# A change to a kernel

A Trainium2 kernel in Tile. Each change is traced through the code before it is run; then its result is given, and at the end why.

## The inputs

From the reference program:

~~~python
D_MODEL = 1024
BATCH = 1
SEQ = 256
DEPTH = 1
DEC_BATCH = 1
DEC_SEQ = 2048
PAST_LEN = 512
GRID_W = 64
MIX_W = D_MODEL
GROUP_W = MIX_W // 4
N_IN_BLOCKS = 10
D_FF = 4 * D_MODEL
EPS = 1e-6
F_MIN = 1e-30
ADA_CHUNKS = 6
CONV_K = 31
CONV_PAD = CONV_K // 2
GM_CHUNK = 128
GM_HEADS = 4
GM_HD = GROUP_W // GM_HEADS
HG_HEADS = 4
HG_DK = GROUP_W // HG_HEADS
HG_CHUNK = 64
S5_IN = 16
S5_GROUPS = GROUP_W // S5_IN
S5_P = 64
POS_BASE = 10000.0
kernel_name = 'hybrid_diffusion_ctx_prefix_step'
_first_inputs = setup_inputs
_narrow_inputs = setup_inputs
~~~

The reference program's inputs, by name, type and shape:

~~~text
x_prompt: float32 [1, 256, 1024]
x_sample: float32 [1, 2048, 1024]
state_hgrn: float32 [1, 1, 2, 4, 64, 64]
state_s5_re: float32 [1, 1, 2, 16, 64]
state_s5_im: float32 [1, 1, 2, 16, 64]
c: float32 [1, 1024]
c_ctx: float32 [1024]
norm1_g: float32 [1, 1024]
norm2_g: float32 [1, 1024]
ada_w: float32 [1, 1024, 6144]
ada_b: float32 [1, 6144]
w_in: float32 [1, 1024, 2560]
conv_w: float32 [1, 31, 256]
conv_b: float32 [1, 256]
conv_ln_g: float32 [1, 256]
conv_ln_b: float32 [1, 256]
gmlp_norm_g: float32 [1, 256]
gmlp_ws: float32 [1, 4, 128, 128]
gmlp_bs: float32 [1, 4, 128]
hgrn_lb_logits: float32 [2, 1, 256]
hgrn_norm_g: float32 [1, 256]
s5_a_re: float32 [1, 2, 16, 64]
s5_a_im: float32 [1, 2, 16, 64]
s5_log_dt: float32 [1, 2, 16]
s5_b_re: float32 [1, 2, 16, 64, 16]
s5_b_im: float32 [1, 2, 16, 64, 16]
s5_c_re: float32 [1, 2, 16, 16, 64]
s5_c_im: float32 [1, 2, 16, 16, 64]
s5_d: float32 [1, 256]
s5_glu_w: float32 [1, 256, 256]
s5_glu_b: float32 [1, 256]
w_out: float32 [1, 1024, 1024]
mlp_w1: float32 [1, 1024, 4096]
mlp_w2: float32 [1, 4096, 1024]
final_norm_g: float32 [1024]
~~~

## The kernel

This version passes the check below. Parts that the changes do not touch are left out, as marked.

~~~python
import math
from contextlib import ExitStack
import numpy as np
import concourse.bass as bass
import concourse.tile as tile
from concourse import mybir
from concourse._compat import with_exitstack
F32 = mybir.dt.float32
F32R = mybir.dt.float32r
I32 = mybir.dt.int32
AF = mybir.ActivationFunctionType
ALU = mybir.AluOpType
AX = mybir.AxisListType
PSUM = bass.MemoryType.PSUM
DRAM = bass.MemoryType.DRAM
D_MODEL = 1024
GW = 256
GRID_W = 64
EPS = 1e-6
F_MIN = 1e-30
CONV_K = 31
PAD = 15
HEADS = 4
DK = 64
S5G = 16
S5L = 8
CTX = 256
LAT = 2048
TOK = CTX + LAT
JC = CTX // S5L
JL = LAT // S5L
J = JC + JL
CH = 128
NCH = TOK // CH
TWO_PI = 2.0 * math.pi
BLOCKS = [(0, 256, 0)] + [(256 + 512 * i, 512, 1) for i in range(4)]
DEFER = (1, 3)
AHEAD = 2
X0 = 3132
ROT = ((0, 1, 2, 3), (0, 1))
P1_ORDER = [1, 2, 3, 4, 0]
class Carve:
    def __init__(self, tile_):
        self.t, self.end, self.tags, self.n = tile_, 0, {}, {}
    def tile(self, shape, dt, tag, name, bufs=1):
        size = int(np.prod(shape[1:]))
        if tag not in self.tags:
            self.tags[tag] = (self.end, size)
            self.end += size * bufs
        at, most = self.tags[tag]
        i = self.n[tag] = (self.n.get(tag, -1) + 1) % bufs
        assert size <= most and self.end <= self.t.shape[1]
        v = self.t[:, at + i * most:at + i * most + size]
        if len(shape) > 2:
            v = v.rearrange("p (a b) -> p a b", a=shape[1])
        return v
@with_exitstack
def trunk_kernel(ctx, tc, I, O):
    nc = tc.nc
    V, A, G, PE, SP = nc.vector, nc.scalar, nc.gpsimd, nc.tensor, nc.sync
    dram = ctx.enter_context(tc.tile_pool(name="dram", bufs=1, space=DRAM))
    cst = ctx.enter_context(tc.tile_pool(name="cst", bufs=1))
    wts = ctx.enter_context(tc.tile_pool(name="wts", bufs=1))
    act = ctx.enter_context(tc.tile_pool(name="act", bufs=1))
    psums = {}
    uid = [0]
    def nm(s):
        uid[0] += 1
        return f"{s}_{uid[0]}"
    def pg():
        return psums["g"].tile([128, 512], F32, tag="pg", name=nm("pg"))
    def pa():
        return psums["a"].tile([128, 512], F32, tag="pa", name=nm("pa"))
    def pb():
        return psums["b"].tile([128, 512], F32, tag="pb", name=nm("pb"))
    def pdd():
        return psums["d"].tile([128, 512], F32, tag="pd", name=nm("pd"))
    def psc():
        return psums["s"].tile([128, 1024], F32, tag="ps", name=nm("psc"))
    def f32(ap):
        return ap.bitcast(F32)
    def const(name, shape, src, dt=F32, pool=None, q=None):
        t = (pool or cst).tile(shape, dt, tag=name, name=name)
        (q or SP).dma_start(t, src)
        return t
    s5p = cst.tile([128, 3, 16], F32, tag="s5p", name="s5p")
    A.dma_start(s5p, I["s5_par"])
    cond = const("cond", [128, 8, 2], I["cond"], q=A)
    adab = const("adab", [128, 48], I["ada_b"], q=A)
    n1g = const("n1g", [128, 8], I["norm1_g"], q=A)
    sel = const("sel", [128, 2], I["sel"], q=A)
    lbl = const("lbl", [128, 4], I["hgrn_lb_logits"], q=A)
    ident = const("ident", [128, 128], I["ident"], q=A)
    ones = cst.tile([128, 128], F32, tag="ones", name="ones")
    V.memset(ones, 1.0)
    hones = cst.tile([128, 128], F32, tag="hones", name="hones")
    G.memset(hones, 0.0)
    G.memset(hones[0:64, 0:64], 1.0)
    G.memset(hones[64:128, 64:128], 1.0)
    hind = cst.tile([128, 2], F32, tag="hind", name="hind")
    V.tensor_copy(hind, hones[:, 0:128:64])
    epsb = cst.tile([128, 1], F32, tag="epsb", name="epsb")
    V.memset(epsb, EPS)
    lb = cst.tile([128, 4], F32, tag="lb", name="lb")
    omlb = cst.tile([128, 4], F32, tag="omlb", name="omlb")
    lbt = cst.tile([128, 4], F32, tag="lbt", name="lbt")
    def lower_bounds():
        V.tensor_tensor(lb, lbl, lbl, ALU.subtract)
        A.activation(lb, lb, AF.Exp)
        V.reciprocal(lbt, lb)
        V.tensor_tensor(lb, lb, lbt, ALU.mult)
        V.tensor_tensor(lb, lb, lb, ALU.subtract)
        V.tensor_scalar(omlb, lb, -1.0, 1.0, ALU.mult, ALU.add)
    nlo = [0]
    def wtile():
        return wts.tile([128, 2, 1024], F32R, tag="whl", name=nm("whl"), bufs=4)
    def split_unit(raw, pool_only, w=1024, every=3, t=None):
        t = t or wtile()
        hi, lo = t[:, 0, :], t[:, 1, :]
        A.activation(hi[:, :w], raw[:, :w], AF.Copy)
        nlo[0] += 1
        if pool_only or nlo[0] % every == 0:
            for h_ in (slice(0, 512), slice(512, w)):
                G.tensor_tensor(lo[:, h_], raw[:, h_], f32(hi[:, h_]), ALU.subtract)
        else:
            V.tensor_tensor(lo[:, :w], raw[:, :w], f32(hi[:, :w]), ALU.subtract)
        return hi, lo
    def load_unit(src, pool_only=True, every=3):
        raw = wts.tile([128, 1024], F32, tag="wraw", name=nm("wraw"), bufs=3)
        SP.dma_start(raw, src)
        return split_unit(raw, pool_only, every=every)
    kept = {}
    def kept_unit(name, i, pool_only=True, every=3, keep=True):
        t = wtile()
        if (name, i) in kept:
            SP.dma_start(f32(t), f32(kept[name, i]))
            return t[:, 0, :], t[:, 1, :]
        raw = wts.tile([128, 1024], F32, tag="wraw", name=nm("wraw"), bufs=3)
        SP.dma_start(raw, I[name][i])
        split_unit(raw, pool_only, every=every, t=t)
        kept[name, i] = dt_(f"{name}_hl{i}", [128, 2, 1024], F32R)
        SP.dma_start(f32(kept[name, i]), f32(t))
        return t[:, 0, :], t[:, 1, :]
    def gemm_cm(ps, n, unit, hs, ts=None):
        ts = ts or slice(0, n)
        hi, lo = unit
        for k in range(8):
            wh, wl = hi[:, k * 128:(k + 1) * 128], lo[:, k * 128:(k + 1) * 128]
            xh, xl = hs[k]
            PE.matmul(ps[:, :n], wh, xh[:, ts], start=k == 0, stop=False)
            PE.matmul(ps[:, :n], wh, xl[:, ts], start=False, stop=False)
            PE.matmul(ps[:, :n], wl, xh[:, ts], start=False, stop=k == 7)
    csil = cst.tile([128, 8, 2], F32, tag="csil", name="csil")
    A.activation(csil, cond, AF.Sigmoid)
    V.tensor_tensor(csil, csil, cond, ALU.mult)
    adaT = cst.tile([128, 48, 2], F32, tag="adaT", name="adaT")
    gs1 = cst.tile([128, 2, 8], F32, tag="gs1", name="gs1")
    gs2 = cst.tile([128, 2, 8], F32, tag="gs2", name="gs2")
    def dt_(name, shape, dt=F32):
        return dram.tile(shape, dt, tag=name, name=name)
    NB = len(BLOCKS)
    hD = [dt_(f"hD{b}", [2, 128, 8, BLOCKS[b][1]], F32R) for b in range(NB)]
    mixD = [dt_(f"mixD{b}", [128, 8, BLOCKS[b][1]]) for b in range(NB)]
    qD = [dt_(f"qD{b}", [128, 4, BLOCKS[b][1]]) for b in range(NB)]
    oD = [dt_(f"oD{b}", [128, 2, BLOCKS[b][1]]) for b in range(NB)]
    uD = [dt_(f"uD{b}", [128, 2, BLOCKS[b][1]]) for b in range(NB)]
    s5uD = [dt_("s5uDc", [CTX, GW]), dt_("s5uDl", [LAT, GW])]
    s5yD = [dt_("s5yDc", [CTX, GW]), dt_("s5yDl", [LAT, GW])]
    phcD = dt_("phcD", [128, 1024])
    smD = dt_("smD", [128, 72 * 16])
    kdD = dt_("kdD", [16, S5G, 15, 16])
    tabD = dt_("tabD", [S5G, 128, 640])
    def xblock(pool, b, bufs=1, w=None, halves=1, engs=None, pos=False):
        t0, n, _ = BLOCKS[b]
        x8 = pool.tile([128, 8, w or n], F32, tag="x8", name=nm("x8"), bufs=bufs)
        for h_ in range(halves):
            ks = slice(h_ * 8 // halves, (h_ + 1) * 8 // halves)
            SP.dma_start(x8[:, ks, :n], I["xT"][:, t0:t0 + n].rearrange("(k p) t -> p k t", p=128)[:, ks])
            if pos and h_ == 0:
                SP.dma_start(posr, I["pos_r"])
                SP.dma_start(posc, I["pos_c"])
        if b > 0:
            r0 = (t0 - CTX) // GRID_W
            nr = n // GRID_W
            for k in range(8):
                v = x8[:, k, :n].rearrange("p (r c) -> p r c", c=GRID_W)
                if k < 4:
                    p_ = posr[:, k, r0:r0 + nr].unsqueeze(2).to_broadcast([128, nr, GRID_W])
                else:
                    p_ = posc[:, k - 4, :].unsqueeze(1).to_broadcast([128, nr, GRID_W])
                (engs or (G, V))[k % len(engs or (G, V))].tensor_tensor(v, v, p_, ALU.add)
        return x8
    def rms_rstd(pool, x8, n, eng=None, ps=None, cols=False):
        acc = None
        for k in range(8):
            sq = pool.tile([128, x8.shape[2]], F32, tag="sq", name=nm("sq"), bufs=2)
            A.activation(sq[:, :n], x8[:, k, :n], AF.Square)
            if acc is None:
                acc = sq
            else:
                (eng or G).tensor_tensor(acc[:, :n], acc[:, :n], sq[:, :n], ALU.add)
        ps = ps or pa()
        if cols:
            return rstd_cols(acc, n, 1.0 / D_MODEL, ps)
        PE.matmul(ps[:, :n], ones, acc[:, :n], start=True, stop=True)
        return rstd_of(ps, n, 1.0 / D_MODEL)
    def rstd_sums(sq, n, ps, heads=1):
        ind = hind if heads > 1 else ones[:, 0:1]
        for i in range(n // 128):
            PE.matmul(ps[:, i * heads:(i + 1) * heads], sq[:, i * 128:(i + 1) * 128], ind, start=True, stop=True)
    def rstd_rows(n, scale, ps, heads=1, in_place=False, sums=None):
        m = n // 128
        r = act.tile([128, 8], F32, tag="rcol", name=nm("rcol"), bufs=2)[:, :m * heads]
        A.activation(r, ps[:, :m * heads] if sums is None else sums, AF.Sqrt, bias=epsb, scale=scale)
        V.reciprocal(r, r)
        for i in range(m):
            for h in range(heads):
                w = 128 // heads
                PE.matmul(ps[h * w:(h + 1) * w, i * 128:(i + 1) * 128],
                          r[:, i * heads + h:i * heads + h + 1].to_broadcast([128, w]), ident, start=True, stop=True)
        if in_place:
            return ps
        rstd = act.tile([128, 512], F32, tag="rstd", name=nm("rstd"), bufs=2)
        A.activation(rstd[:, :n], ps[:, :n], AF.Copy)
        return rstd
    def rstd_cols(sq, n, scale, ps, heads=1, in_place=False):
        rstd_sums(sq, n, ps, heads=heads)
        return rstd_rows(n, scale, ps, heads, in_place)
    def rstd_of(ps, n, scale, in_place=False):
        A.activation(ps[:, :n], ps[:, :n], AF.Sqrt, bias=epsb, scale=scale)
        rstd = ps if in_place else act.tile([128, 512], F32, tag="rstd", name=nm("rstd"), bufs=2)
        V.reciprocal(rstd[:, :n], ps[:, :n])
        return rstd
    def hl(pool, w=512):
        hi = pool.tile([128, w], F32R, tag="hi", name=nm("hi"))
        lo = pool.tile([128, w], F32R, tag="lo", name=nm("lo"))
        return hi, lo
    def modulate1(pool, hpool, x8, n, rstd, gain, shift, k, w=512, t=None):
        if t is None:
            t = pool.tile([128, w], F32, tag="hm", name=nm("hm"), bufs=2)
        V.scalar_tensor_tensor(t[:, :n], x8[:, k, :n], gain[:, k:k + 1], rstd[:, :n], ALU.mult, ALU.mult)
        hi, lo = hl(hpool, w)
        A.activation(hi[:, :n], t[:, :n], AF.Identity, bias=shift[:, k:k + 1])
        V.scalar_tensor_tensor(lo[:, :n], t[:, :n], shift[:, k:k + 1], f32(hi[:, :n]), ALU.add, ALU.subtract)
        return hi, lo
    def modulate(pool, hpool, x8, n, rstd, gain, shift, w=512, hms=None):
        return [modulate1(pool, hpool, x8, n, rstd, gain, shift, k, w, hms and hms[k % 2]) for k in range(8)]
    rt8 = cst.tile([128, 16], F32, tag="rt8", name="rt8")
    def s5_pack(pk):
        cut = lambda o, k: pk[:, 16 * o:16 * o + 16 * k]
        pw = {q: (cut(2 + i, 1), cut(3 + i, 1)) for i, q in ((0, 1), (2, 2), (4, 4))}
        pb = [cut(8 + 16 * i, 16).rearrange("p (g n) -> p g n", g=16) for i in range(2)]
        pc = [cut(40 + 16 * i, 16).rearrange("p (g n) -> p g n", g=16) for i in range(2)]
        return cut(0, 1), cut(1, 1), pw, pb, pc
    def cmul(eng, o, a, b, tmp):
        eng.tensor_tensor(o[0], a[0], b[0], ALU.mult)
        eng.tensor_tensor(tmp, a[1], b[1], ALU.mult)
        eng.tensor_tensor(o[0], o[0], tmp, ALU.subtract)
        eng.tensor_tensor(o[1], a[0], b[1], ALU.mult)
        eng.tensor_tensor(tmp, a[1], b[0], ALU.mult)
        eng.tensor_tensor(o[1], o[1], tmp, ALU.add)
    def s5_small(sp):
        def sm(tag, shape=(128, 16)):
            return sp.tile(list(shape), F32, tag=tag, name=nm(tag))
        are, aim, ldt = (s5p[:, i, :] for i in range(3))
        pk = sm("pk", (128, 72 * 16))
        cfr, cfi, pw, pb, pc = s5_pack(pk)
        def tt(o, a, b, op):
            V.tensor_tensor(o, a, b, op)
# ... lines 270 to 288 left out
        MAGIC = 12582912.0
# ... lines 290 to 292 left out
        def reduce_angle(r, th, kk):
            V.tensor_scalar(kk, th, 1.0 / TWO_PI, MAGIC, ALU.mult, ALU.add)
            V.tensor_scalar(kk, kk, MAGIC, None, ALU.subtract)
            V.scalar_tensor_tensor(r, kk, -C1, th, ALU.mult, ALU.add)
            V.scalar_tensor_tensor(r, kk, -C2, r, ALU.mult, ALU.add)
            V.scalar_tensor_tensor(r, kk, -C3, r, ALU.mult, ALU.add)
            V.tensor_scalar(r, r, 3.1415925, -3.1415925, ALU.min, ALU.max)
        def sincos(si, co, cm1, r):
            A.activation(si, r, AF.Sin)
            A.activation(cm1, r, AF.Sin, scale=0.5)
            V.scalar_tensor_tensor(cm1, cm1, -2.0, cm1, ALU.mult, ALU.mult)
            V.tensor_scalar(co, cm1, 1.0, None, ALU.add)
# ... lines 305 to 330 left out
        def csq(o, a):
            tt(o[0], a[0], a[0], ALU.mult)
            tt(t1, a[1], a[1], ALU.mult)
            tt(o[0], o[0], t1, ALU.subtract)
            V.scalar_tensor_tensor(o[1], a[0], 2.0, a[1], ALU.mult, ALU.mult)
# ... lines 336 to 355 left out
    def s5_tables(sp, scr, small):
        def sm(tag, shape=(128, 16)):
            return sp.tile(list(shape), F32, tag=tag, name=nm(tag))
# ... lines 359 to 383 left out
        def cm(o, a, br, bi, g_, n):
            t = [sm(x, (128, 512))[:, :2 * g_ * n].rearrange("p (r g n) -> p r g n", r=2, n=n) for x in ("tA", "tB")]
            for t_, b_ in zip(t, (br, bi)):
                V.tensor_tensor(t_, a, b_.unsqueeze(1).unsqueeze(3).to_broadcast([128, 2, g_, n]), ALU.mult)
            V.tensor_tensor(o[:, 0], t[0][:, 0], t[1][:, 1], ALU.subtract)
            V.tensor_tensor(o[:, 1], t[0][:, 1], t[1][:, 0], ALU.add)
        for q in range(4):
# ... lines 391 to 403 left out
            for ri in range(2):
# ... lines 405 to 407 left out
                ps = psums["t" if q < 2 else "u"].tile([128, 512], F32, tag="pt", name=nm("pt"))
# ... lines 409 to 422 left out
                for ri in range(2):
                    V.tensor_scalar(bz[lo_:hi_, ri, :, o_:o_ + 16], t[lo_:hi_, ri, 0:4, 0:16],
                                    -1.0 if ri else 1.0, None, ALU.mult)
            ks = sm("ks", (64, 4, 8, 16))
            ps = psums["t" if q < 2 else "u"].tile([128, 512], F32, tag="pt", name=nm("pt"))
            for j in range(4):
                for ri in range(2):
                    PE.matmul(ps[0:96, j * 128:(j + 1) * 128], bz[:, ri, j, :], t[:, ri, 4 + j, 0:128],
                              start=ri == 0, stop=ri == 1)
            pv = ps.rearrange("p (g d c) -> p g d c", g=4, d=8)
            A.activation(ks[0:16], pv[0:16], AF.Copy)
            A.activation(ks[32:48], pv[32:48, :, ::-1, :], AF.Copy)
            V.tensor_tensor(k0[:, gs, :], k0[:, gs, :], pv[64:80, :, 0, :], ALU.add)
            SP.dma_start(kdD[:, gs, 8:15, :], ks[0:16, :, 1:8, :])
            SP.dma_start(kdD[:, gs, 0:7, :], ks[32:48, :, 0:7, :])
            SP.dma_start(kdD[:, gs, 7, :], k0[:, gs, :])
    def s5_kernels():
        for s in range(8):
            SP.dma_start(tabD[:, 16 * s:16 * s + 16, 0:128].rearrange("g c f -> c g f"),
                         kdD[:, :, 7 - s:15 - s, :].rearrange("c g d o -> c g (d o)"))
    def ada_late(ap_):
        c32 = cond32(ap_)
        for q in range(16):
            aws = []
            for r in range(2):
                aw = ap_.tile([128, 4, 256], F32, tag="awt", name=nm("awt"), bufs=2)
                SP.dma_start(aw, I["ada_w1"][q, :, 4 * r:4 * r + 4, :])
                aws.append(aw)
            ada_unit(pb(), aws, c32, ap_, slice(16 + 2 * q, 18 + 2 * q), A)
            if q == 11:
                for c in range(2):
                    V.scalar_tensor_tensor(gs2[:, c, :], adaT[:, 32:40, c], 1.0, n2g, ALU.add, ALU.mult)
            yield
    tot = cst.tile([128, 4, NCH], F32, tag="tot", name="tot")
    def pass1_save(b, hs):
        n = BLOCKS[b][1]
        if b != P1_ORDER[-1]:
            for k in range(8):
                SP.dma_start(f32(hD[b][0, :, k, :]), f32(hs[k][0][:, :n]))
                SP.dma_start(f32(hD[b][1, :, k, :]), f32(hs[k][1][:, :n]))
    def pass1_h(b, xp, hp, pre):
        t0, n, c = BLOCKS[b]
        x8, rstd = pre
        hs = modulate(xp, hp, x8, n, rstd, gs1[:, c, :], adaT[:, 0:8, c])
        pass1_save(b, hs)
        return hs
    def pass1_x(b, xp):
        x8 = xblock(xp, b, w=512, halves=4)
        return x8, rms_rstd(xp, x8, BLOCKS[b][1], V)
    def gemm_tm(ps, w, xs, wh, wl, first, last):
        xh, xl = xs
        PE.matmul(ps[:, :w], xh, wh, start=first, stop=False)
        PE.matmul(ps[:, :w], xl, wh, start=False, stop=False)
        PE.matmul(ps[:, :w], xh, wl, start=False, stop=last)
    def t_out(b, i, ps, vt, p1):
        A.activation(vt[:, i, :], ps[:, 0:256], AF.Copy)
        st = p1.tile([128, 256], F32, tag="st", name=nm("st"), bufs=2)
        A.activation(st, ps[:, 256:512], AF.Copy)
        r0 = BLOCKS[b][0] + i * 128
        dst = s5uD[0][r0:r0 + 128, :] if b == 0 else s5uD[1][r0 - CTX:r0 - CTX + 128, :]
        SP.dma_start(dst, st)
    def vt_tile(p1):
        return p1.tile([128, 4, 256], F32, tag="vt", name=nm("vt"), bufs=2)
    def q_out(b, ps, p1):
        n = BLOCKS[b][1]
        qn = p1.tile([128, 512], F32, tag="qn", name=nm("qn"))
        A.activation(qn[:, :n], ps[:, :n], AF.Sigmoid)
        V.tensor_tensor(qn[:, :n], ps[:, :n], qn[:, :n], ALU.mult)
        return qn
    def f_tile(p1):
        return p1.tile([128, 1024], F32, tag="f", name=nm("f"), bufs=2)
    def f_out(b, h, ps, f):
        n = BLOCKS[b][1]
        v = f[:, (h % 2) * n:(h % 2 + 1) * n]
        A.activation(v, ps[:, :n], AF.Sigmoid)
        A.activation(v, v, AF.Identity, bias=lb[:, h:h + 1], scale=omlb[:, h:h + 1])
    def pass1_t(b, hs, p1):
        us = [kept_unit("w_p1t", i) for i in range(4)]
        vt = vt_tile(p1)
        for i in range(BLOCKS[b][1] // CH):
            ps = pg()
            for k in range(8):
                wh, wl = (x[:, (k % 2) * 512:(k % 2) * 512 + 512] for x in us[k // 2])
                gemm_tm(ps, 512, [x[:, i * 128:(i + 1) * 128] for x in hs[k]], wh, wl, k == 0, k == 7)
            t_out(b, i, ps, vt, p1)
        return vt
    def pass1_g(b, pair, hs, p1):
        n = BLOCKS[b][1]
        ps = pg()
        gemm_cm(ps, n, kept_unit("w_p1c", 3 * pair), hs)
        qn = q_out(b, ps, p1)
        f = f_tile(p1)
        for hh in range(2):
            ps = pg()
            gemm_cm(ps, n, kept_unit("w_p1c", 3 * pair + 1 + hh), hs)
            f_out(b, 2 * pair + hh, ps, f)
        return qn, f
    def cond32(rpool):
        c32 = rpool.tile([128, 8, 32], F32, tag="c32", name=nm("c32"))
        G.memset(c32, 0.0)
        G.tensor_copy(c32[:, :, 0:2], csil)
        return c32
    def ada_unit(pt, aws, c32, rpool, blocks, eng=None):
        for r in range(2):
            for j in range(4):
                PE.matmul(pt[32 * j:32 * j + 32, 0:256], c32[:, 4 * r + j, :], aws[r][:, j, :],
                          start=r == 0, stop=r == 1)
        row = rpool.tile([128, 256], F32, tag="row", name=nm("row"))
        A.activation(row, pt[:, 0:256], AF.Copy)
        for j in range(2):
            PE.matmul(pt[:, 256 + 2 * j:258 + 2 * j], row[:, j * 128:(j + 1) * 128], sel, start=True, stop=True)
        if eng is A:
            for j, o in enumerate(range(blocks.start, blocks.stop)):
                A.activation(adaT[:, o, :], pt[:, 256 + 2 * j:258 + 2 * j], AF.Identity, bias=adab[:, o:o + 1])
            return
        V.tensor_tensor(adaT[:, blocks, :], pt[:, 256:260].rearrange("p (j c) -> p j c", j=2),
                        adab[:, blocks].unsqueeze(2).to_broadcast([128, 2, 2]), ALU.add)
    def first_block(b, adap, xp, hp, p1):
        t0, n, c = BLOCKS[b]
        m = n // CH
        w = 512 + 2 * 128
        def load(k):
            aw = adap.tile([128, 8, 256], F32, tag="aw", name=nm("aw"), bufs=2)
            SP.dma_start(aw, I["ada_w0"][k])
            raw = wts.tile([128, 1024], F32, tag="wraw", name=nm("wraw"), bufs=3)
            SP.dma_start(raw[:, 0:512], I["w_p1t"][k // 2][:, (k % 2) * 512:(k % 2) * 512 + 512])
            SP.dma_start(raw[:, 512:w].rearrange("p (u f) -> p u f", u=2),
                         I["w_p1c"][0:2, :, k * 128:(k + 1) * 128].rearrange("u p f -> p u f"))
            return aw, raw
        c32 = cond32(adap)
        x8 = xblock(xp, b, w=512, halves=4, engs=(V, G, V), pos=True)
        loads = [load(k) for k in range(4)]
        yield
        ps = pg()
        for k in range(0, 8, 2):
            sq = [xp.tile([128, 512], F32, tag=tag, name=nm("sq"), bufs=2) for tag in ("sq", "hm")]
            for i in range(2):
                A.activation(sq[i][:, :n], x8[:, k + i, :n], AF.Square)
            V.tensor_tensor(sq[0][:, :n], sq[0][:, :n], sq[1][:, :n], ALU.add)
            PE.matmul(ps[:, :n], ones, sq[0][:, :n], start=k == 0, stop=k == 6)
        rstd = rstd_of(ps, n, 1.0 / D_MODEL)
        yield
        pts, pcs = None, None
        hs, ws_ = [], []
        def ready(k):
            aw, raw = loads[k]
            ada_unit(pa(), (aw[:, 0:4], aw[:, 4:8]), c32, adap, slice(k, k + 9, 8))
            V.scalar_tensor_tensor(gs1[:, :, k], adaT[:, 8 + k, :], 1.0, n1g[:, k:k + 1].to_broadcast([128, 2]),
                                   ALU.add, ALU.mult)
            hs.append(modulate1(xp, hp, x8, n, rstd, gs1[:, c, :], adaT[:, 0:8, c], k))
            ws_.append(split_unit(raw, True, w))
        ready(0)
        for k in range(8):
            if k < 7:
                ready(k + 1)
            hi, lo = ws_[k]
            if k == 0:
                pts = [psums["w"].tile([128, 512], F32, tag="pw", name=nm("pw")) for _ in range(m - 1)] + [pg()]
                pcs = [pg(), pg()]
            for i in range(m):
                gemm_tm(pts[i], 512, [x[:, i * 128:(i + 1) * 128] for x in hs[k]], hi[:, 0:512], lo[:, 0:512],
                        k == 0, k == 7)
            for i in range(2):
                ws = slice(512 + 128 * i, 640 + 128 * i)
                PE.matmul(pcs[i][:, :n], hi[:, ws], hs[k][0][:, :n], start=k == 0, stop=False)
                PE.matmul(pcs[i][:, :n], hi[:, ws], hs[k][1][:, :n], start=False, stop=False)
                PE.matmul(pcs[i][:, :n], lo[:, ws], hs[k][0][:, :n], start=False, stop=k == 7)
            if k + 4 < 8:
                loads.append(load(k + 4))
        state0.append((b, pts, pcs, hs, p1))
    state0 = []
    def first_out():
        b, pts, pcs, hs, p1 = state0[0]
        m, n = len(pts), BLOCKS[b][1]
        pass1_save(b, hs)
        vt = vt_tile(p1)
        qn = q_out(b, pcs[0], p1)
        f = f_tile(p1)
        f_out(b, 0, pcs[1], f)
        for i in (m - 1,) + tuple(range(m - 1)):
            t_out(b, i, pts[i], vt, p1)
        ps = pg()
        gemm_cm(ps, n, kept_unit("w_p1c", 2), hs)
        f_out(b, 1, ps, f)
        first.extend((hs, vt, (qn, f)))
    first = []
    def hgrn_local(b, pair, qn, f, vt, p1, qz, Sx, masks_):
        t0, n, c = BLOCKS[b]
        n2 = 2 * n
        m = n // CH
        m2 = 2 * m
        c0 = t0 // CH
        def w(tag):
            return p1.tile([128, 1024], F32, tag=tag, name=nm(tag), bufs=2)
        kt, q, at = w("kt"), w("q"), w("at")
        f = f[:, :n2]
        for hh in range(2):
# ... lines 620 to 623 left out
        al = p1.tile([128, 256], F32, tag="al", name=nm("al"), bufs=2)
        def score(sc, i, z, c, x):
            for j in range(128 // c):
                s_, t_ = (slice(i * 128 + c * r, i * 128 + c * r + c) for r in (j, j ^ x))
                PE.matmul(sc[c * j:c * j + c, c * i:c * i + c], kt[:, s_], z[:, t_], start=True, stop=True)
        def blocks(sc, c):
            return sc[:, :c * m2].rearrange("p (m t) -> p m t", t=c)
# ... lines 631 to 637 left out
        tnx = p1.tile([128, 768], F32, tag="tnx", name=nm("tnx"), bufs=2)
        a3 = at[:, :n2].rearrange("p (m t) -> p m t", t=128)
        for lv in range(7):
            cs = 1 << lv
            mm = n2 // (2 * cs)
            def v4(t, lo_, hi_, half):
                return t[lo_:hi_, :n2].rearrange("p (m two c) -> p m two c", two=2, c=cs)[:, :, half, :]
            tv = tcur.rearrange("p (m two) -> p m two", two=2)
            def tb(lo_, hi_, half):
                return tv[lo_:hi_, :, half:half + 1].to_broadcast([64, mm, cs])
            if lv < len(qz):
                z = qz[lv]
            else:
                z = p1.tile([128, 1024], F32, tag="qzr", name=nm("qzr"), bufs=2)
# ... lines 652 to 657 left out
            for hh in range(2):
                for i in range(hh * m, hh * m + m):
                    score(sc, i, z, max(32, cs), lv >= 5)
                hs_ = slice(hh * hm, hh * hm + hm)
                for eng, lo_, hi_, half in ((V, 0, 64, 0), (G, 64, 128, 1)):
# ... lines 663 to 665 left out
            V.tensor_tensor(v4(q, 64, 128, 0), v4(q, 64, 128, 0), tb(64, 128, 1), ALU.mult)
            if lv == 6:
                V.tensor_tensor(tot[:, 2 * pair:2 * pair + 2, c0:c0 + m],
                                tv[:, :, 0].rearrange("p (h m) -> p h m", h=2),
                                tv[:, :, 1].rearrange("p (h m) -> p h m", h=2), ALU.mult)
            else:
                nxt = tnx[:, 512 * (lv % 2):512 * (lv % 2) + mm]
                V.tensor_tensor(nxt, tv[:, :, 0], tv[:, :, 1], ALU.mult)
                tcur = nxt
            if lv >= 5:
                for o_ in range(0, 128, cs):
                    x_ = o_ ^ cs
                    A.activation(a3[o_:o_ + cs, :, x_:x_ + cs], blocks(sc, cs)[o_:o_ + cs], AF.Copy)
            else:
                V.copy_predicated(blocks(al, 32), masks_[:, lv, :].unsqueeze(1).to_broadcast([128, m2, 32]),
                                  blocks(sc, 32))
            if lv == 4:
                for o_ in range(0, 128, 32):
                    A.activation(a3[o_:o_ + 32, :, o_:o_ + 32], blocks(al, 32)[o_:o_ + 32], AF.Copy)
# ... lines 685 to 691 left out
        for i in range(m):
            for hh in range(2):
                h = 2 * pair + hh
                PE.matmul(po[hh * 64:hh * 64 + 64, i * 128:i * 128 + 128], vt[:, i, h * 64:h * 64 + 64],
                          at[:, hh * n + i * 128:hh * n + i * 128 + 128], start=True, stop=True)
        ol = at
        A.activation(ol[:, :n], po[:, :n], AF.Copy)
        SP.dma_start(oD[b][:, pair, :], ol[:, :n])
        for hh in range(2):
            h = 2 * pair + hh
            for i in range(m):
                o_ = 512 + (hh * m + i) * 64
                PE.matmul(po[:, o_:o_ + 64], kt[:, hh * n + i * 128:hh * n + i * 128 + 128],
                          vt[:, i, h * 64:h * 64 + 64], start=True, stop=True)
        pd = po[:, 512:512 + m2 * 64].rearrange("p (h m v) -> p h m v", h=2, v=64)
        St, i0 = (Sx[0], 0) if b == 0 else (Sx[1], c0 - CTX // CH)
# ... lines 708 to 731 left out
    def s5_io(sp):
        s0 = sp.tile([128, 2, 16], F32, tag="s0", name="s0")
        SP.dma_start(s0[:, 0, :], I["state_s5_re"])
        SP.dma_start(s0[:, 1, :], I["state_s5_im"])
        return s0
    def s5_ctx(sp, phc, rtc):
        def w(tag):
            return sp.tile([128, 16, JC], F32, tag=tag, name=nm(tag))
        u = w("u")
        pu = pdd()
        for q in range(4):
            zc = sp.tile([JC, 8, 64], F32, tag="zc", name=nm("zc"), bufs=2)
            SP.dma_start(zc, s5uD[0][:, 64 * q:64 * q + 64].rearrange("(j s) c -> j s c", s=8))
            uc = sp.tile([JC, 4, 128], F32, tag="uc", name=nm("uc"))
# ... lines 746 to 752 left out
        for q in range(4):
            ta = sp.tile([128, 4, 256], F32, tag="ta", name=nm("ta"), bufs=2)
            SP.dma_start(ta, tabD[4 * q:4 * q + 4, :, 128:384].rearrange("g p f -> p g f"))
            for gq in range(4):
                g = 4 * q + gq
                for ri in range(2):
                    PE.matmul(pds[ri][:, g * JC:(g + 1) * JC], ta[:, gq, 128 * ri:128 * ri + 128], u[:, g, :],
                              start=True, stop=True)
        d = [w("dr"), w("di")]
        for ri in range(2):
# ... lines 763 to 766 left out
        def rot(eng, a):
            m = [w(f"m{i}") for i in range(4)]
            for o, x, y_ in ((m[0], a[0], phc[0]), (m[1], a[1], phc[1]), (m[2], a[1], phc[0]), (m[3], a[0], phc[1])):
                eng.tensor_tensor(o, x, y_, ALU.mult)
            return m
# ... lines 772 to 781 left out
        so = sp.tile([128, 2, 16], F32, tag="so", name="so")
# ... lines 783 to 793 left out
        py = pdd()
        for q in range(4):
            tb = sp.tile([128, 4, 384], F32, tag="tb", name=nm("tb"), bufs=2)
# ... lines 797 to 802 left out
        for qh in range(2):
            yc = sp.tile([128, 4, 256], F32, tag="ta", name=nm("yc"), bufs=2)
# ... lines 805 to 812 left out
    def s5_lat(sp, s0):
        pk = sp.tile([128, 72 * 16], F32, tag="pk", name="pk2")
        SP.dma_start(pk, smD)
        _, _, _, pb, pc = s5_pack(pk)
        for q in range(4):
            cs = slice(64 * q, 64 * q + 64)
            zl = sp.tile([128, 2, 8, 64], F32, tag="zl", name=nm("zl"))
            for a in range(2):
                SP.dma_start(zl[:, a], s5uD[1][1024 * a:1024 * a + 1024, cs].rearrange("(j s) c -> j s c", s=8))
            ul = sp.tile([128, 2, 4, 128], F32, tag="ul", name=nm("ul"))
# ... lines 823 to 825 left out
            yl = sp.tile([128, 2, 8, 64], F32, tag="yl", name=nm("yl"))
            for gq in range(4):
                g = 4 * q + gq
                def w(tag, bufs=2):
                    return sp.tile([128, JL], F32, tag=tag, name=nm(tag), bufs=bufs)
                tab = sp.tile([128, 640], F32, tag="tab", name=nm("tab"), bufs=2)
                SP.dma_start(tab, tabD[g])
                ph = sp.tile([128, 2, JL], F32, tag="ph", name=nm("ph"), bufs=2)
                v = [ph[:, ri, :].rearrange("p (a b) -> p a b", a=16) for ri in range(2)]
                cmul(G, v, [x[:, g, :].unsqueeze(1).to_broadcast([128, 16, 16]) for x in pb],
                     [x[:, g, :].unsqueeze(2).to_broadcast([128, 16, 16]) for x in pc],
                     sp.tile([128, 16, 16], F32, tag="tC", name=nm("tC")))
# ... lines 838 to 843 left out
                for ri in range(2):
                    PE.matmul(ps[:, JL * ri:JL * ri + JL], tab[:, 128 + 128 * ri:256 + 128 * ri], u,
                              start=True, stop=True)
                d2 = sp.tile([128, 2, JL], F32, tag="d", name=nm("d"), bufs=2)
                pv = ps.rearrange("p (r j) -> p r j", r=2)
# ... lines 849 to 851 left out
                def rot(a, dve):
                    m = [w(f"m{i}", 1 if i < 3 else 2) for i in range(4)]
                    for i, (x, y_) in enumerate(((0, pr), (1, pi), (1, pr), (0, pi))):
                        (V if i in dve else G).tensor_tensor(m[i], a[:, x, :], y_, ALU.mult)
                    return m
# ... lines 857 to 859 left out
                gg = sp.tile([128, 2, JL], F32, tag="d", name=nm("gg"), bufs=2)
# ... lines 861 to 864 left out
                sq = sp.tile([128, 2, JL], F32, tag="d", name=nm("sq"), bufs=2)
                hh = sp.tile([128, 2, JL], F32, tag="hh", name=nm("hh"), bufs=2)
# ... lines 867 to 873 left out
                for a in range(2):
                    as_ = slice(128 * a, 128 * a + 128)
                    PE.matmul(ps[:, as_], u[:, as_], tab[:, 0:128], start=True, stop=False)
                    PE.matmul(ps[:, as_], hh[:, 0, as_], tab[:, 384:512], start=False, stop=False)
                    PE.matmul(ps[:, as_], hh[:, 1, as_], tab[:, 512:640], start=False, stop=True)
                A.activation(yl[:, :, :, 16 * gq:16 * gq + 16],
                             ps[:, :JL].rearrange("j (a s c) -> j a s c", a=2, s=8), AF.Copy)
# ... lines 881 to 883 left out
    def s5_out(b, sp):
        t0, n, _ = BLOCKS[b]
        yt = sp.tile([128, n // 128, 256], F32, tag="ytk", name=nm("ytk"))
# ... lines 887 to 889 left out
        for hf in range(2):
# ... lines 891 to 893 left out
            y = sp.tile([128, n], F32, tag=f"yo{hf}", name=nm("yo"))
            A.activation(y[:, :n], ps[:, :n], AF.Copy)
            t = sp.tile([128, n], F32, tag="gt", name=nm("gt"))
# ... lines 897 to 901 left out
            V.tensor_tensor(y[:, :n], y[:, :n], t[:, :n], ALU.mult)
            yc.append(y)
        for hf in range(2):
            ps = pb()
            for k in range(2):
                PE.matmul(ps[:, :n], gluw[:, k, hf * 128:hf * 128 + 128], yc[k][:, :n], start=k == 0, stop=k == 1)
            sg = sp.tile([128, n], F32, tag="gt", name=nm("sgd"))
# ... lines 909 to 911 left out
    def pass2(b, p2, hp, hs, Sx, gates, gmg, gmw, gmb):
# ... lines 913 to 915 left out
        if hs is None:
            hs = []
            for k in range(8):
                hi, lo = hl(hp)
                SP.dma_start(f32(hi[:, :n]), f32(hD[b][0, :, k, :]))
                SP.dma_start(f32(lo[:, :n]), f32(hD[b][1, :, k, :]))
                hs.append((hi, lo))
        def w(tag, bufs=1):
            return p2.tile([128, 512], F32, tag=tag, name=nm(tag), bufs=bufs)
# ... lines 925 to 936 left out
        vraw = p2.tile([128, 4, 256], F32, tag="vraw", name=nm("vraw"), bufs=1)
        sr = p2.tile([128, 16], F32, tag="sr", name=nm("sr"))
# ... lines 939 to 955 left out
        for pair in range(2):
# ... lines 957 to 961 left out
            for i in range(m):
                for hh in range(2):
                    h = 2 * pair + hh
                    PE.matmul(psv[hh * 64:hh * 64 + 64, i * 128:i * 128 + 128],
                              vraw[:, i, h * 64:h * 64 + 64], gmw[:, h, :], start=True, stop=True)
            sv = w("uv", 2)
            V.tensor_tensor(sv[:, :n].rearrange("p (m t) -> p m t", t=128),
# ... lines 969 to 973 left out
        for pair in range(2):
# ... lines 975 to 978 left out
            V.tensor_tensor(sg[:, :n], pz[:, :n], sg[:, :n], ALU.mult)
            gates.append((b, pair, p2, sg, Sx))
            yield
    def hgrn_out(b, pair, p2, sg, Sx):
# ... lines 983 to 985 left out
        def w(tag, bufs=1):
            return p2.tile([128, 512], F32, tag=tag, name=nm(tag), bufs=bufs)
# ... lines 988 to 993 left out
        for i in range(m):
            for hh in range(2):
                PE.matmul(po[hh * 64:hh * 64 + 64, i * 128:i * 128 + 128], St[:, 2 * pair + hh, i0 + i + 1, :],
                          qe[hh][:, i * 128:i * 128 + 128], start=True, stop=True)
        V.tensor_tensor(ol[:, :n], po[:, :n], ol[:, :n], ALU.add)
        sq = w("ws", 2)
        A.activation(sq[:, :n], ol[:, :n], AF.Square)
        pn = pa()
        PE.matmul(pn[:, :n], hones, sq[:, :n], start=True, stop=True)
        rstd = rstd_of(pn, n, 1.0 / DK, True)
        V.scalar_tensor_tensor(ol[:, :n], ol[:, :n], hgg[:, pair:pair + 1], rstd[:, :n], ALU.mult, ALU.mult)
        G.tensor_tensor(ol[:, :n], ol[:, :n], sg[:, :n], ALU.mult)
        SP.dma_start(mixD[b][:, 4 + pair, :], ol[:, :n])
    def conv(b, p2):
        t0, n, c = BLOCKS[b]
        u2 = p2.tile([128, 2, n + 2 * PAD], F32, tag="u2", name=nm("u2"), bufs=1)
# ... lines 1010 to 1018 left out
        def w(tag, bufs=1):
            return p2.tile([128, n], F32, tag=tag, name=nm(tag), bufs=bufs)
# ... lines 1021 to 1029 left out
        ps = pb()
        PE.matmul(ps[:, :n], ones, s[:, :n], start=True, stop=True)
        sq = [w("ct", 2), w("ct", 2)]
        for i in range(2):
# ... lines 1034 to 1036 left out
        ps = pb()
        PE.matmul(ps[:, :n], ones, sq[0][:, :n], start=True, stop=True)
        rstd = rstd_of(ps, n, 1.0 / GW, True)
        for i in range(2):
            V.tensor_tensor(acc[i][:, :n], acc[i][:, :n], rstd[:, :n], ALU.mult)
# ... lines 1042 to 1046 left out
    def tmp(p3, n):
        return p3.tile([128, n], F32, tag="t", name=nm("t"), bufs=4)
    def mix_out(b, p3, hp, tick, sqp=None, w=None):
        t0, n, c = BLOCKS[b]
        x8 = xblock(p3, b, p3_bufs[n])
        hs = []
        for k in range(8):
# ... lines 1054 to 1057 left out
            V.tensor_tensor(lo[:, :n], mx, f32(hi[:, :n]), ALU.subtract)
            hs.append((hi, lo))
        for o in range(8):
            ps = pg()
# ... lines 1062 to 1065 left out
        return x8, rms_rstd(sqp or p3, x8, n, V if sqp else G, cols=b == 0)
    def mlp_in(b, x8, rstd, p3, hp, hms=None):
        n, c = BLOCKS[b][1:]
        return modulate(p3, hp, x8, n, rstd, gs2[:, c, :], adaT[:, 24:32, c], n, hms)
    def mlp_up(b, quart, h2, p3, hp, tick):
        n = BLOCKS[b][1]
        fs = []
        for f in range(8):
# ... lines 1074 to 1080 left out
            V.tensor_tensor(lo, r, f32(hi), ALU.subtract)
            fs.append((hi, lo))
            tick()
        return fs
    def mlp_down(b, quart, fs, x8, tick, os=range(8), ts=None):
        t0, n, c = BLOCKS[b]
        ts = ts or slice(0, n)
        n = ts.stop - ts.start
        for o in os:
            ps = pg()
            gemm_cm(ps, n, load_unit(I["mlp_w2"][o, quart], False, 2 if ts.start or n < BLOCKS[b][1] else 3), fs, ts)
            V.scalar_tensor_tensor(x8[:, o, ts], ps[:, :n], adaT[:, 40 + o, c:c + 1], x8[:, o, ts],
                                   ALU.mult, ALU.add)
            tick()
    def final(b, x8, p3, ts=None):
        t0 = BLOCKS[b][0]
        ts = ts or slice(0, BLOCKS[b][1])
        n = ts.stop - ts.start
        xs = x8[:, :, ts]
        rstd = rms_rstd(p3, xs, n, V if b == NB - 1 else G)
        for o in range(8):
            eng = V
            eng.scalar_tensor_tensor(xs[:, o, :], xs[:, o, :], fng[:, o:o + 1], rstd[:, :n], ALU.mult, ALU.mult)
            (A if b == NB - 1 and o % 2 else SP).dma_start(
                O["yT"][o * 128:(o + 1) * 128, t0 + ts.start:t0 + ts.stop], xs[:, o, :])
    p3_bufs = {256: 1, 512: 2}
    posr = cst.tile([128, 4, 32], F32, tag="posr", name="posr")
    posc = cst.tile([128, 4, 64], F32, tag="posc", name="posc")
    n2g = cst.tile([128, 8], F32, tag="n2g", name="n2g")
    fng = cst.tile([128, 8], F32, tag="fng", name="fng")
    cvw = cst.tile([128, 2, 31], F32, tag="cvw", name="cvw")
    cvb = cst.tile([128, 2], F32, tag="cvb", name="cvb")
    lng = cst.tile([128, 2], F32, tag="lng", name="lng")
    lnb = cst.tile([128, 2], F32, tag="lnb", name="lnb")
    hgg = cst.tile([128, 2], F32, tag="hgg", name="hgg")
    glub = cst.tile([128, 2], F32, tag="glub", name="glub")
    def more_consts():
        for t, src in ((n2g, I["norm2_g"]),
                       (fng, I["final_norm_g"]),
                       (cvw, I["conv_w"]),
                       (cvb, I["conv_b"]),
                       (lng, I["conv_ln_g"]),
                       (lnb, I["conv_ln_b"]),
                       (hgg, I["hgrn_norm_g"]),
                       (glub, I["s5_glu_b"])):
            SP.dma_start(t, src)
    def pool(stack, name, bufs=1, side="left"):
        return stack.enter_context(tc.tile_pool(name=name, bufs=bufs, side=side))
    def psum(stack, **banks):
        for key, n in banks.items():
            psums[key] = stack.enter_context(tc.tile_pool(name=nm("ps" + key), bufs=n, space=PSUM))
    def run(gen):
        for _ in gen:
            pass
    def step(gen, k=1):
        for _ in range(k):
            next(gen, None)
    psum(ctx, g=3, a=1)
    edge = pool(ctx, "edge", side="right").tile([128, 8], F32, tag="edge", name="edge")
    G.memset(edge, 0.0)
    e2 = ExitStack()
    spool = pool(e2, "spool", side="right")
    scr = spool.tile([128, 2, 2304], F32, tag="Sl", name="scr")
    hp = None
    with ExitStack() as e1:
        p1a = pool(e1, "p1a")
        es = ExitStack()
        s5s = pool(es, "s5s")
        s5t = pool(es, "s5t")
        psum(es, t=1)
        with ExitStack() as ea:
            psum(ea, w=3)
            adap = pool(ea, "adap")
            hp = pool(e2, "hp", 8, side="right")
            ex = ExitStack()
            xp = pool(ex, "xp", side="right")
            start = first_block(P1_ORDER[0], adap, xp, hp, p1a)
            step(start, 1)
            small = s5_small(s5s)
            more_consts()
            run(start)
            lower_bounds()
            first_out()
        hs, vt, gates = first
        with ExitStack() as e:
            psum(e, u=3)
            s5_tables(s5t, scr, small)
        es.close()
        psum(e1, s=2)
        Sx = [spool.tile([128, 4, 4, 64], F32, tag="Sc", name="Sc"),
              spool.tile([128, 4, LAT // CH + 2, 64], F32, tag="Sl", name="Sl")]
        pre = pass1_x(P1_ORDER[1], xp)
        state = [hs, vt, pre]
        def prep(i):
            b, pair = P1_ORDER[i // 2], i % 2
            if i == 0:
                g_ = gates
            else:
                if pair == 0:
                    state[1] = pass1_t(b, state[0], p1a)
                g_ = pass1_g(b, pair, state[0], p1a)
            vt = state[1]
            if pair == 1 and i // 2 + 1 < NB:
                state[0] = pass1_h(P1_ORDER[i // 2 + 1], xp, hp, state[2])
                if i // 2 + 2 < NB:
                    state[2] = pass1_x(P1_ORDER[i // 2 + 2], xp)
                else:
                    ex.close()
            return g_ + (vt,)
        ready = [prep(0), prep(1)]
        p1 = pool(e1, "p1")
        masks_ = p1.tile([128, 5, 32], I32, tag="masks", name="masks")
        for o_ in range(0, 128, 32):
            SP.dma_start(masks_[o_:o_ + 32], I["masks"][o_:o_ + 32, :, o_:o_ + 32])
        qz = [p1.tile([128, 1024], F32, tag=f"qz{lv}", name=f"qz{lv}") for lv in range(3)]
        for z in qz:
            G.memset(z, 0.0)
        prev = None
        for i in range(2 * NB):
            cur = hgrn_local(P1_ORDER[i // 2], i % 2, *ready[i], p1, qz, Sx, masks_)
            for _ in range(5):
                step(cur)
                if prev:
                    step(prev)
            prev = cur
            if i == 0:
                s5_kernels()
            if i + 2 < 2 * NB:
                ready.append(prep(i + 2))
        run(prev)
        hs = state[0]
        p2 = pool(e2, "p2", side="right")
        gm = [const("gmg", [128, 256], I["gmlp_norm_g"], F32, p2, SP),
              const("gmw", [128, 4, 128], I["gmlp_ws"], F32, p2, SP),
              const("gmb", [128, 2, 128], I["gmlp_bs"], F32, p2, SP)]
        def all2():
            gates = []
            for b in P1_ORDER[-1:] + P1_ORDER[:-1]:
                for i, _ in enumerate(pass2(b, p2, hp, hs if b == P1_ORDER[-1] else None, Sx, gates, *gm)):
                    if i in DEFER and b != P1_ORDER[-1]:
                        hgrn_out(*gates.pop(0))
                    yield
            for g_ in gates:
                hgrn_out(*g_)
        second = all2()
        step(second, 2)
    lcst = pool(ctx, "lcst")
    x0p = pool(ctx, "x0p")
    def x0():
        return Carve(x0p.tile([128, X0], F32, tag="x0", name=nm("x0")))
    gluw = lcst.tile([128, 2, 256], F32, tag="gluw", name="gluw")
    hgrn_states(Sx)
    e3 = ExitStack()
    psum(e3, b=1, d=3)
    sk = pool(e3, "sk")
    phc = sk.tile([128, 2, 16, JC], F32, tag="phc", name="phc")
    SP.dma_start(phc.rearrange("p r g j -> p (r g j)"), phcD)
    phc = [phc[:, 0], phc[:, 1]]
    rtc = sk.tile([128, 16, JC], F32, tag="rtc", name="rtc")
    s0 = s5_io(sk)
    V.tensor_copy(rtc, rt8.unsqueeze(2).to_broadcast([128, 16, JC]))
    V.memset(rtc[:, :, 0:1], 0.0)
    late = ada_late(pool(e3, "adal"))
    def s5_all():
        cv0 = so0 = x0()
        with ExitStack() as e:
            yield from s5_ctx(pool(e, "s5c"), phc, rtc)
        SP.dma_start(gluw, I["s5_glu_w"])
        s5_out(0, so0)
        yield
        conv(0, cv0)
        yield
        with ExitStack() as e:
            yield from s5_lat(pool(e, "s5l"), s0)
# ... lines 1255 to 1266 left out
    def tick():
        nt[0] += 1
        if nt[0] % 3 == 0:
            step(s5)
            step(late)
    def none():
        pass
    class Sq:
        def tile(self, shape, dt, tag, name, bufs):
            return p2.tile([128, 512], F32, tag="uv", name=name, bufs=2)
    x8, rstd = mix_out(0, x0(), hp, tick, Sq(), 512)
    e2.close()
    e4 = ExitStack()
    h30 = pool(e4, "h30", 19, side="right")
    p30 = pool(e4, "p30", side="right")
    cv1 = pool(e4, "cv1", side="right")
    hms = cv1.tile([128, 2, 512 + 2 * PAD], F32, tag="u2", name="hms")
    h2 = mlp_in(0, x8, rstd, p30, h30, [hms[:, i, 0:256] for i in range(2)])
# ... lines 1285 to 1295 left out
    pad = pool(e5, "pad").tile([128, 112], F32, tag="pad", name="pad")
# ... lines 1297 to 1303 left out
    e4.close()
    h3b = pool(e5, "h3b", 11, side="right")
    so = pool(e5, "so", side="right")
    for b in range(1, NB):
        x8, h2 = nxt
# ... lines 1309 to 1328 left out
def _layout(x):
    f = np.float32
    c = {}
    A = lambda n: np.asarray(x[n])
# ... lines 1333 to 1335 left out
    def chan(v, k):
        return v.reshape(k, 128).T
# ... lines 1338 to 1345 left out
    def unit(cols):
        return cols.reshape(8, 128, 128).transpose(1, 0, 2).reshape(128, 1024)
    av, ag, gu, gv, hq, hi, hg, hff, hfb, su = (w[:, i] for i in range(10))
    half = lambda v, i: v[:, i * 128:(i + 1) * 128]
    hd = lambda v, i: v[:, i * 64:(i + 1) * 64]
    fg = [unit(np.concatenate([hd(hff, h), hd(hfb, h)], 1)) for h in range(4)]
    c["w_p1c"] = np.stack([unit(half(hq, 0)), fg[0], fg[1], unit(half(hq, 1)), fg[2], fg[3]])
    c["w_p1t"] = np.concatenate([hi, su], 1).reshape(4, 2, 128, 512).transpose(0, 2, 1, 3).reshape(4, 128, 1024)
    c["w_p2c"] = np.stack([unit(half(v, i)) for v in (av, ag, gu, hg) for i in range(2)])
    c["w_p2t"] = gv.reshape(2, 4, 128, 256).transpose(0, 2, 1, 3).reshape(2, 128, 1024)
# ... lines 1356 to 1378 left out
    c["sel"] = np.tile(np.eye(32, 2, dtype=f), (4, 1))
    s, t = np.arange(128)[:, None], np.arange(128)[None, :]
    lv = np.zeros((128, 128), np.int32)
    for i in range(7):
        lv[((s >> i) != (t >> i)) & ((s >> (i + 1)) == (t >> (i + 1)))] = i + 1
    c["masks"] = np.stack([(lv == i + 1).astype(np.int32) for i in range(5)], 1)
    freq = np.exp(f(-math.log(10000.0)) * np.arange(256, dtype=f) / f(256))
    def table(n):
        a = np.arange(n, dtype=f)[:, None] * freq
        v = np.concatenate([np.sin(a), np.cos(a)], 1).T
        return v.reshape(4, 128, n).transpose(1, 0, 2)
# ... lines 1390 to 1392 left out
_OUTS = {"yT": (1024, TOK), "hgrn": (128, 4, 64), "s5_re": (128, 16), "s5_im": (128, 16)}
def kernel(**inputs):
# ... lines 1395 to 1398 left out
    arrays, I, O = {}, {}, {}
    for name, a in laid.items():
        arrays[f"in_{name}_dram"] = a
        I[name] = nc.dram_tensor(f"in_{name}_dram", a.shape, mybir.dt.from_np(a.dtype), kind="ExternalInput").ap()
    for name, shape in _OUTS.items():
        O[name] = nc.dram_tensor(f"out_{name}_dram", shape, F32, kind="ExternalOutput").ap()
    with tile.TileContext(nc, schedule_with_timeline_sim=True) as tc:
        trunk_kernel(tc, I, O)
    r = _run(nc, [arrays], core_ids=[0]).results[0]
# ... lines 1408 to 1414 left out
~~~

## The check

Each version is built for the chip and then run in the instruction-level simulator with its race detector on. The run must end, and the outputs must be finite and agree with the reference within bounds. A version can fail by a data race, a semaphore race, a deadlock, NaN or inf, wrong values, a read of memory that it has not written, or a refusal by the build. The simulator fills memory that was never written with NaN and refuses most reads of bytes that still belong to an earlier tile. Tile gives a tile its slot at its first write; tiles of one tag take their slots in the order in which the code first writes them, while other ready work may be reordered; a deadlock over slots is found when the kernel is built. The race detector takes semaphore waits and drains, with what follows from them, as order. Queue order serves between TensorE's matmuls and transposes, except in the row-tile case below; on another engine it does not order a compute instruction's write after an earlier compute instruction's read, whatever the distance. It also counts as data races, when nothing orders them, two engines on one PSUM bank and 32-partition quadrant, reads included; two matmuls from different row tiles of one tiling mode into one bank and quadrant; and two Pool instructions in which different Q7 cores both read or both write the same 16 partitions, the cores being counted from each operand's start partition. A wait on an engine's compute instruction covers its earlier compute instructions. Most reads of SBUF or PSUM bytes last written under another tensor's name are refused, padding included.

## Change 1, to the kernel above

~~~diff
--- before.py
+++ after.py
@@ -130,6 +130,10 @@
         SP.dma_start(raw, src)
         return split_unit(raw, pool_only, every=every)
     kept = {}
+    def kept_tile(name, i):
+        if (name, i) not in kept:
+            kept[name, i] = dt_(f"{name}_hl{i}", [128, 2, 1024], F32R)
+        return kept[name, i]
     def kept_unit(name, i, pool_only=True, every=3, keep=True):
         t = wtile()
         if (name, i) in kept:
@@ -138,8 +142,7 @@
         raw = wts.tile([128, 1024], F32, tag="wraw", name=nm("wraw"), bufs=3)
         SP.dma_start(raw, I[name][i])
         split_unit(raw, pool_only, every=every, t=t)
-        kept[name, i] = dt_(f"{name}_hl{i}", [128, 2, 1024], F32R)
-        SP.dma_start(f32(kept[name, i]), f32(t))
+        SP.dma_start(f32(kept_tile(name, i)), f32(t))
         return t[:, 0, :], t[:, 1, :]
     def gemm_cm(ps, n, unit, hs, ts=None):
         ts = ts or slice(0, n)
@@ -466,8 +469,8 @@
         hs = modulate(xp, hp, x8, n, rstd, gs1[:, c, :], adaT[:, 0:8, c])
         pass1_save(b, hs)
         return hs
-    def pass1_x(b, xp):
-        x8 = xblock(xp, b, w=512, halves=4)
+    def pass1_x(b, xp, xq):
+        x8 = xblock(xq, b, w=512, halves=4)
         return x8, rms_rstd(xp, x8, BLOCKS[b][1], V)
     def gemm_tm(ps, w, xs, wh, wl, first, last):
         xh, xl = xs
@@ -570,7 +573,12 @@
             V.scalar_tensor_tensor(gs1[:, :, k], adaT[:, 8 + k, :], 1.0, n1g[:, k:k + 1].to_broadcast([128, 2]),
                                    ALU.add, ALU.mult)
             hs.append(modulate1(xp, hp, x8, n, rstd, gs1[:, c, :], adaT[:, 0:8, c], k))
-            ws_.append(split_unit(raw, True, w))
+            t = wtile()
+            ws_.append(split_unit(raw, True, w, t=t))
+            SP.dma_start(f32(kept_tile("w_p1t", k // 2)[:, :, (k % 2) * 512:(k % 2) * 512 + 512]), f32(t[:, :, 0:512]))
+            for u in range(2):
+                SP.dma_start(f32(kept_tile("w_p1c", u)[:, :, k * 128:(k + 1) * 128]),
+                             f32(t[:, :, 512 + 128 * u:640 + 128 * u]))
         ready(0)
         for k in range(8):
             if k < 7:
@@ -1169,30 +1177,33 @@
         psum(e1, s=2)
         Sx = [spool.tile([128, 4, 4, 64], F32, tag="Sc", name="Sc"),
               spool.tile([128, 4, LAT // CH + 2, 64], F32, tag="Sl", name="Sl")]
-        pre = pass1_x(P1_ORDER[1], xp)
+        xqs = [pool(ex, "xq", side="right"), xp]
+        pre = pass1_x(P1_ORDER[1], xp, xqs[0])
         state = [hs, vt, pre]
+        early = []
         def prep(i):
             b, pair = P1_ORDER[i // 2], i % 2
             if i == 0:
                 g_ = gates
             else:
                 if pair == 0:
-                    state[1] = pass1_t(b, state[0], p1a)
+                    state[1] = early.pop() if early else pass1_t(b, state[0], p1a)
                 g_ = pass1_g(b, pair, state[0], p1a)
             vt = state[1]
             if pair == 1 and i // 2 + 1 < NB:
                 state[0] = pass1_h(P1_ORDER[i // 2 + 1], xp, hp, state[2])
                 if i // 2 + 2 < NB:
-                    state[2] = pass1_x(P1_ORDER[i // 2 + 2], xp)
+                    state[2] = pass1_x(P1_ORDER[i // 2 + 2], xp, xqs[(i // 2 + 1) % 2])
                 else:
                     ex.close()
             return g_ + (vt,)
         ready = [prep(0), prep(1)]
+        early.append(pass1_t(P1_ORDER[1], state[0], p1a))
         p1 = pool(e1, "p1")
         masks_ = p1.tile([128, 5, 32], I32, tag="masks", name="masks")
         for o_ in range(0, 128, 32):
             SP.dma_start(masks_[o_:o_ + 32], I["masks"][o_:o_ + 32, :, o_:o_ + 32])
-        qz = [p1.tile([128, 1024], F32, tag=f"qz{lv}", name=f"qz{lv}") for lv in range(3)]
+        qz = [wts.tile([128, 1024], F32, tag="wraw", name=f"qz{lv}", bufs=3) for lv in range(3)]
         for z in qz:
             G.memset(z, 0.0)
         prev = None
~~~

### Trace

1. The hunks in order.
 - `kept_tile` creates a DRAM tile [128, 2, 1024] on first request, and `kept_unit` stores through it.
 - `pass1_x` takes a second pool `xq` for `x8`; `sq` stays in `xp`.
 - `first_block` splits into an explicit `whl` tile and stores its parts with three SP DMAs per k: one into w_p1t unit k//2, two into w_p1c units 0 and 1.
 - A pool `xq` is opened on the right inside `ex`; x8 tiles alternate between `xq` and `xp`.
 - `prep(2)` takes its vt from `early`, filled by a `pass1_t` issued after `prep(1)`.
 - The three `qz` tiles move from pool `p1` to `wts`, tag `wraw`, bufs=3.

2. Are the stored halves the right columns? `load(k)` fills `raw[:, 0:512]` from `w_p1t[k // 2]` columns (k%2)*512 onward.
 - k=0: unit 0, columns 0:512. k=3: unit 1, columns 512:1024. k=7: unit 3, columns 512:1024. The store uses the same unit and columns.
 - For w_p1c, raw columns 512+128u come from unit u, columns k*128 onward; at k=7 that is 896:1024 in both source and destination.
 - Over eight trips each of the four w_p1t tiles gets two halves, and each of the two w_p1c tiles gets eight pieces of 128. All 2×1024 elements are written.

3. Is every byte of `t` that is stored written? `split_unit(raw, True, w, t=t)` writes `hi[:, :768]` on A and lo 0:512 and 512:768 on G. The DMAs read 0:512, 512:640 and 640:768 of both halves. Columns 768:1024 are never read. Shapes match: [128,2,512] and [128,2,128]. A bitcast of same-size elements on a slice is legal, and SP DMA between SBUF and DRAM is legal too.

4. Can `kept_unit` find a half-filled tile? A key enters `kept` at its first piece. The first reader of w_p1t is the early `pass1_t`, after `run(start)`; w_p1c 0 and 1 are first read in `prep(2)`. `first_out` asks for unit 2, not yet kept, so it takes the miss branch. The Trainium skill's page "DMA: Bandwidth & Descriptors" says a DMA that reads what another wrote needs that one's completion, queue order being no substitute. Both sides go through tracked tiles, so the framework emits the waits. The values match a fresh split: copy, then subtract.

5. Does a later `wraw` tile wait on a live `qz`? This would be the deadlock: qz0 to qz2 take all three slots until the last `hgrn_local`. The `wraw` users are the loads of `first_block`, `load_unit`, and the miss branch of `kept_unit`.
 - Misses before qz: unit 2 in `first_out`; units 3, 4, 5 in `prep(1)` via `3 * pair` with pair=1.
 - The early `pass1_t` asks for w_p1t 0..3, all kept in step 2.
 - Loop i=0, `prep(2)`: units 0, 1, 2, all kept. i=1, `prep(3)`: 3, 4, 5, kept. Middle, i=4, `prep(6)`: w_p1t 0..3 and 0, 1, 2. Last, `prep(9)` at i=7: 3, 4, 5.
 No miss falls inside the loop. `step(second, 2)` follows `run(prev)`, so any `kept_unit` miss there waits on readers already issued.

6. Are the qz bytes clean? Each is [128, 1024] F32, exactly the raw size, and `G.memset(z, 0.0)` covers all of it before use. The memsets wait for the raws of units 3, 4, 5, which are released once split.

7. Does the early `pass1_t` block `hgrn_local(0)`? `qn` has one slot: the first holds until `hgrn_local(0)` reads it, so the A write of the second `qn` waits, with its `pg` held. That leaves two of three `pg` banks for the early gemms, which drain through `t_out` on A. The `hgrn_local` banks that print as 1024 wide are tag `ps`, not `pg`. The blocked write already stood ahead of `hgrn_local(0)`; other ready work passes it. vt has two slots: block 1's and the early one for block 2. The third comes at `prep(4)`, after loops i=1 and i=2 have stepped i=1's generator ten times, with the same vt order as before. `whl` has four slots, and the early call takes four after units 3 to 5 are consumed by matmuls that need only `pg`.

8. Are `hs` and `x8` right? `early` uses `state[0]` after `prep(1)` set it to the h of `P1_ORDER[1]`, the block `prep(2)` wants. x8 for `P1_ORDER[1]` is in `xq`, `[2]` in `xqs[1]` = `xp`, `[3]` in `xq`, `[4]` in `xp`. At `prep(7)` `pass1_h` reads the last x8, then `ex.close()` drops `xq` and then `xp`, last in first out; `p2` opens later on that side.

9. Does it fit? Growth is 16384 for `xq` minus 12288 for qz, net 4096 per partition. Bytes in the loop phase:
 - cst about 5184; wts 32768 + 12288 = 45056; act 4160; edge 32.
 - spool 4096 + 18432 = 22528; hp 32768; xp 16384 + 4096 + 4096 = 24576; xq 16384.
 - p1a: vt 8192, st 2048, qn 2048, f 8192 = 20480.
 - p1: masks 640, kt/q/at 24576, al 2048, tnx 6144, qzr 8192 = 41600.
 Total 212768. The Trainium skill's SBUF page gives about 208 KiB usable, about 212,800 bytes. The printed tiles fit with a few dozen bytes to spare. Part of `hgrn_local` is left out; a further tile there would exceed this, but none is shown.

10. Other peaks: `xq` opens after `es.close()`, so the `s5_tables` phase does not hold it. After `ex.close()` the `p2` phase has 12288 fewer bytes in p1. PSUM pools are unchanged at 3+1+4 banks.

11. Neighbours on engines: the three added DMAs per k only read `t`, which PE also reads. The next writer of that `whl` slot waits for both. No new Pool pair and no new PSUM access appears beyond `pg` tiles of an existing kind.

12. Weighing: steps 2 to 8 show no ordering or content fault. The riskiest new access is the `G.memset` of qz in the `wraw` slots, closed by every unit that the loop asks for being in `kept` before it, so that no fourth `wraw` tile is wanted. What remains is the thin margin of step 9, which could turn into a build refusal. The forecast is that the version passes.

Verdict before the run: it passes the check (chance of passing: 77 in 100).

### Result

The version passed the check. It also gave the right result on a Trainium2 chip.

## Why change 1 passed

A near version deadlocked:

~~~text
DeadlockException: Deadlock detected!
Tile x8_462_3739 (needed by I-3740, InstDMACopy from kernel.py::178) is waiting for a slot of tag 'x8' of pool 'xp' (bufs=1); all of that tag's slots are held by x8_260_1495.
Tile wraw_301_1930 (needed by I-1931, InstDMACopy from kernel.py::139) is waiting for a slot of tag 'wraw' of pool 'wts' (bufs=3); all of that tag's slots are held by qz0_1693, qz1_1694, qz2_1695.
Tile hi_337_2503 (needed by I-2505, InstActivation from kernel.py::243) is waiting for a slot of tag 'hi' of pool 'hp' (bufs=8); all of that tag's slots are held by hi_237_1433, hi_240_1439, hi_243_1445, hi_246_1451, hi_249_1457, hi_252_1463, hi_255_1469, hi_258_1475.
[cut]
~~~

From that version to this one:

~~~diff
--- before.py
+++ after.py
@@ -131,4 +131,8 @@
         return split_unit(raw, pool_only, every=every)
     kept = {}
+    def kept_tile(name, i):
+        if (name, i) not in kept:
+            kept[name, i] = dt_(f"{name}_hl{i}", [128, 2, 1024], F32R)
+        return kept[name, i]
     def kept_unit(name, i, pool_only=True, every=3, keep=True):
         t = wtile()
@@ -139,6 +143,5 @@
         SP.dma_start(raw, I[name][i])
         split_unit(raw, pool_only, every=every, t=t)
-        kept[name, i] = dt_(f"{name}_hl{i}", [128, 2, 1024], F32R)
-        SP.dma_start(f32(kept[name, i]), f32(t))
+        SP.dma_start(f32(kept_tile(name, i)), f32(t))
         return t[:, 0, :], t[:, 1, :]
     def gemm_cm(ps, n, unit, hs, ts=None):
@@ -571,5 +574,10 @@
                                    ALU.add, ALU.mult)
             hs.append(modulate1(xp, hp, x8, n, rstd, gs1[:, c, :], adaT[:, 0:8, c], k))
-            ws_.append(split_unit(raw, True, w))
+            t = wtile()
+            ws_.append(split_unit(raw, True, w, t=t))
+            SP.dma_start(f32(kept_tile("w_p1t", k // 2)[:, :, (k % 2) * 512:(k % 2) * 512 + 512]), f32(t[:, :, 0:512]))
+            for u in range(2):
+                SP.dma_start(f32(kept_tile("w_p1c", u)[:, :, k * 128:(k + 1) * 128]),
+                             f32(t[:, :, 512 + 128 * u:640 + 128 * u]))
         ready(0)
         for k in range(8):
~~~

The weak point is the `qz` tiles in tag `wraw`: they hold all three slots until the last `hgrn_local`, so any later `wraw` tile wanted inside that loop can never get one. The rule is in the message: a tile waits for a slot of its tag, and "all of that tag's slots are held by qz0_1693, qz1_1694, qz2_1695".

The near version has the same `qz` placement, but `first_block` keeps nothing. Units 2 to 5 of `w_p1c` are kept before `qz`, and the early `pass1_t` loads all four `w_p1t` units before it too. Units 0 and 1 of `w_p1c` first reach `kept_unit` in `prep(2)`, after `qz`, and miss. That is likely wraw_301_1930, whose load is `SP.dma_start(raw, I[name][i])`; the message names no unit. The `hi` and `x8` waits likely follow, since block 2's `hs` and its successors cannot be released.

Here `kept_tile("w_p1c", u)` is filled piece by piece in `first_block`, eight columns blocks of 128 for each of two units. `(name, i) in kept` then holds before the loop for every unit that the loop asks for, and the hit branch takes only a `whl` tile. The pieces carry the same columns that `load` brought in, so values stay right. The chip run gave the right result.

The trace in hindsight. Step 5 decided it: it listed every `wraw` user before and inside the loop and found no miss at `prep(2)`, `prep(3)`, `prep(6)` or `prep(9)`. That rests on steps 2 and 4, which show units 0 and 1 complete and kept. 

Step 9 recounts to 212768 bytes, with `cst` rounded to 32-byte tiles, and a few dozen below about 212,800. It did not count the left-out lines of `hgrn_local`; the build's acceptance settles that the space suffices, not the exact margin. Step 7's account of the `qn` slot leans on the scheduler passing other ready work and on left-out `hgrn_local` lines; the completed build settles that no slot cycle arises.

To carry over. When long-lived tiles are moved into a tag that fills all its slots, list every later request for that tag by loop trip, cache misses included, and check that each cached entry that is asked for while the long-lived tiles hold the slots is made before they are first written.
